# A change to a kernel

A Trainium2 kernel in raw Bass. Each change is traced through the code before it is run; then its result is given, and at the end why.

## The inputs

From the reference program:

~~~python
D_MODEL = 1024
BATCH = 1
SEQ = 512
DEPTH = 1
DEC_BATCH = 8
DEC_SEQ = 4
PAST_LEN = 1024
PAGE_SIZE = 128
A_HEADS = 8
A_DK = 128
A_DV = 128
A_CHUNK = 32
B_HEADS = 8
B_KV_HEADS = 2
B_HEAD_DIM = 128
B_GROUP = B_HEADS // B_KV_HEADS
IDX_HEADS = 4
IDX_DIM = 64
TOPK_MAX = 256
Q_BLOCK = 64
N_BUCKETS = 32
MAX_DISTANCE = 128
PEER_HEADS = 8
N_KEYS = 128
N_EXPERTS = N_KEYS * N_KEYS
PEER_DKEY = 256
PEER_HALF = PEER_DKEY // 2
PEER_TOPK = 16
PEER_BLOCK = 256
ALPHA = (2.0 * DEPTH) ** 0.25
BETA = (8.0 * DEPTH) ** -0.25
LN_EPS = 1e-5
RMS_EPS = 1e-6
IN_SIZES = (A_HEADS * A_DK, A_HEADS * A_DK, A_HEADS * A_DV, A_HEADS * A_DV,
            B_HEADS * B_HEAD_DIM, B_KV_HEADS * B_HEAD_DIM, B_KV_HEADS * B_HEAD_DIM,
            IDX_HEADS * IDX_DIM, IDX_DIM, IDX_HEADS, D_MODEL, D_MODEL)
IN_WIDTH = sum(IN_SIZES)
kernel_name = 'hybrid_hgrn2_dsa_peer_step'
F32 = jnp.float32
~~~

The reference program's inputs, by name, type and shape:

~~~text
x_prompt: float32 [1, 512, 1024]
x_sample: float32 [8, 4, 1024]
cache_k: float32 [1, 80, 128, 2, 128]
cache_v: float32 [1, 80, 128, 2, 128]
cache_kidx: float32 [1, 80, 128, 64]
state_hgrn: float32 [1, 8, 8, 128, 128]
page_table: int32 [8, 8]
c_prompt: float32 [1, 1024]
c_sample: float32 [8, 1024]
w_ada: float32 [1, 1024, 6144]
b_ada: float32 [1, 6144]
w_in: float32 [1, 1024, 8004]
lb_param: float32 [2, 1024]
a_gnorm: float32 [1, 128]
t5_table: float32 [32, 8]
w_out: float32 [1, 1024, 1024]
ln1_g: float32 [1, 1024]
ln1_b: float32 [1, 1024]
w_peer_q: float32 [1, 1024, 2048]
peer_sub_keys: float32 [1, 2, 128, 128]
peer_u: float32 [1, 16384, 1024]
peer_v: float32 [1, 16384, 1024]
ln2_g: float32 [1, 1024]
ln2_b: float32 [1, 1024]
~~~

## The kernel

This version passes the check below. Parts that the changes do not touch are left out, as marked.

~~~python
import math
from dataclasses import dataclass
from contextlib import ExitStack
import numpy as np
import concourse.bass as bass
from concourse import mybir
F32 = mybir.dt.float32
U32 = mybir.dt.uint32
I32 = mybir.dt.int32
ALU = mybir.AluOpType
ACT = mybir.ActivationFunctionType
AX = mybir.AxisListType
P = 128
D = 1024
KD = D // P
SEQ = 512
TILES = SEQ // P
NB, NS = 8, 4
ST = NB * NS
N = SEQ + ST
PAST, PAGE = 1024, 128
PAGES = PAST // PAGE
H = 8
# ... lines 24 to 32 left out
COLS = {"qa": 0, "fa": 1024, "ia": 2048, "ga": 3072, "qb": 4096, "kv": 5120, "ix": 5632, "gate_a": 5956, "gate_b": 6980}
WIN = 8004
SH1, SC1, G1, SH2, SC2, G2 = range(6)
PH, PK, TOPK = 8, 128, 16
GROUP = 2
# ... lines 38 to 41 left out
def dap(ap, offset, pattern):
    return bass.AP(ap.tensor, ap.offset + offset, pattern)
def constants():
# ... lines 45 to 50 left out
    c["ident"] = np.eye(P)
# ... lines 52 to 54 left out
    own = (s // NS == t // NS)
# ... lines 56 to 61 left out
    keep[SEQ::NS] = 0
    c["keep"] = np.tile(keep, (P, 1))
    c["ownseq"] = np.arange(ST)[:, None] // NS == np.arange(NB)[None]
# ... lines 65 to 67 left out
    key = np.concatenate([np.arange(PAST), PAST + np.arange(ST) % NS])
    oh = [(np.arange(32)[:, None] == bucket(PAST + i - key)[None]) for i in range(NS)]
    c["t5s"] = np.concatenate(oh, 0)
    row = np.arange(P)
    c["rowq"] = (row[:, None] // 32 == (row[None] // GQ) % NS)
    c["expand"] = (np.arange(ST)[:, None] == row[None] // GQ)
    c["fold"] = (row[:, None] % ST == np.arange(ST)[None])
    c["iota16"] = np.tile(np.arange(TOPK), (P, 1))
    c["iotap"] = row[:, None]
# ... lines 77 to 80 left out
    def step(self, ins, sem=None):
        sem = sem or self.chain
# ... lines 83 to 86 left out
def program(nc, a, o):
# ... lines 88 to 92 left out
    stores = {name: nc.alloc_semaphore(name) for name in ("p_out", "r_out0", "r_out1", "r_out2", "r_out3", "x_cst", "e_out")}
    stores.update({f"s_wb{i}": nc.alloc_semaphore(f"s_wb{i}") for i in range(3)})
    def sem(name):
        if name in stores:
            return stores[name]
        live.append(nc.alloc_semaphore(name))
        return live[-1]
# ... lines 100 to 110 left out
    PS = es.enter_context(nc.psum_tensor("PS", [P, 8 * 512], F32))
    def bank(i, w=512, p=P, off=0):
        return PS[0:p, 512 * i + off:512 * i + off + w]
    mod_d = nc.dram_tensor("mod_d", [1 + NB, 6 * D], F32, kind="Internal").ap()
# ... lines 115 to 122 left out
    ident = place("ident", [P, P])
# ... lines 124 to 169 left out
    def load_w_in(sp, n):
        name, off, w = chunks[n]
        src = dap(a["w_in"], COLS[name] + off, [[WIN, P], [P * WIN, KD], [1, w]])
        sp.dma_start(wb[:, n % WR, :, 0:w], src).then_inc(s_wb[n % WR], 16)
    s_c, s_x, s_id, s_ba = sem("s_c"), sem("s_x"), sem("s_id"), sem("s_ba")
    s_wa = [sem(f"s_wa{k}") for k in range(KD)]
    m_ct, m_ctready, m_ps, m_row, m_tr, m_xt, m_h, m_ha, m_chain, m_modT = (sem(f"m_{k}") for k in
        ("ct", "ctready", "ps", "row", "tr", "xt", "h", "ha", "chain", "modT"))
    groups = [slice(32 * j, 32 * j + 1 + NB) for j in range(4)]
    seq3 = lambda ap: ap.rearrange("p (b i) -> p b i", i=NS)
    with nc.Block() as block:
# ... lines 181 to 203 left out
        def _(pe):
            pe.wait_ge(s_id, 16)
            pe.wait_ge(s_c, 32)
            for k in range(KD):
                last = nc.tensor.transpose(bank(0, 9, P, 16 * k), c9[:, P * k:P * k + P], ident[0:9, 0:9])
# ... lines 209 to 221 left out
            def flips(k):
# ... lines 223 to 225 left out
                for t in range(TILES):
                    nc.tensor.transpose(bank(4 + k % 2, P, P, P * t), xt[:, t, P * k:P * k + P], ident[:, :])
                nc.tensor.transpose(bank(6 + k % 2, ST), xt[0:ST, TILES, P * k:P * k + P], ident[0:ST, 0:ST]).then_inc(m_xt, 1)
            flips(0)
            flips(1)
            for j in range(4):
                pe.wait_ge(m_row, j + 1)
                for i in range(4):
                    last = nc.tensor.transpose(bank((0, 2, 3, 1)[j], 9, P, 16 * i), modr[groups[j], 0, P * i:P * i + P], ident[groups[j], groups[j]])
# ... lines 235 to 238 left out
        def _(act):
            act.dma_start(ident[:, :], a["ident"]).then_inc(s_id, 16)
# ... lines 241 to 259 left out
        def _(dve):
# ... lines 261 to 267 left out
            c.step(nc.vector.tensor_tensor(lbp[:, :, :], lbp[:, :, :], lbm[:, 2, :].unsqueeze(1).to_broadcast([P, 2, H]), ALU.subtract), m_sm)
# ... lines 269 to 278 left out
            for j in range(4):
                src = bank((0, 2, 3, 1)[j], 64).rearrange("p (k c) -> p k c", c=16)[:, :, 0:9]
                c.step(nc.vector.tensor_copy(modT[:, 4 * j:4 * j + 4, :], src))
            c.step(nc.vector.tensor_scalar(modT[:, KD:2 * KD, :], modT[:, KD:2 * KD, :], 1.0, None, ALU.add), m_modT)
            by_seq = lambda j: modT[:, j, 1:9].unsqueeze(2).to_broadcast([P, NB, NS])
# ... lines 284 to 294 left out
    for n, (name, off, _) in enumerate(chunks):
# ... lines 296 to 301 left out
        elif name in ("qa", "fa"):
# ... lines 303 to 305 left out
    rows_of = [next(n for n, x in enumerate(chunks) if x[0] == "kv"), len(chunks) - 2, len(chunks) - 1]
# ... lines 307 to 312 left out
    unit_of = {(name, chunks[n][1] // 512, j): u for u, (n, name, j) in enumerate(units)}
    unit_of[("ix", 0, 0)] = next(u for u, x in enumerate(units) if x[1] == "ki")
# ... lines 315 to 318 left out
    with nc.Block() as block:
        @block.sync
        def _(sp):
# ... lines 322 to 326 left out
            for j, po in enumerate(("k_prompt", "v_prompt")):
# ... lines 328 to 335 left out
            for j, src, name in ((1, gb0, "gate_b"), (2, qb0, "qb"), (3, ga0, "gate_a")):
                if name == "gate_a":
                    sp.wait_ge(p_sgused, 2)
                else:
                    for half in range(2):
                        u = unit_of[(name, half, 0)]
                        sp.wait_ge(p_free[u % SLOTS], u // SLOTS + 1)
                sp.dma_start(dap(mix_d, j * P * H * N, [[2 * P, P], [P * 2 * P, H // 2], [1, 2 * P]]),
                             src[:, :, :].rearrange("p (a b) w -> p a (b w)", b=2)).then_inc(p_mix, 16)
            sp.wait_ge(p_modr, 8)
            for j in range(4):
                sp.dma_start(dap(mod_d, 512 * j, [[6 * D, 1 + NB], [2048, 3], [1, 512]]), modr[groups[j], :, :]).then_inc(p_modout, 16)
            sp.wait_ge(p_kvS, 1)
            for j, so in enumerate(("k_sample", "v_sample")):
# ... lines 350 to 363 left out
        def _(pe):
# ... lines 365 to 371 left out
            for u, (n, kind, j) in enumerate(units):
# ... lines 373 to 387 left out
                if kind == "kw":
                    pe.wait_ge(p_kiw, 1)
                    for t in range(TILES + 1):
                        m = P if t < TILES else ST
                        last = nc.tensor.transpose(bank(b0, ID + IH, m, KWCOL * t), kiw[:, P * t:P * t + m], ident[0:ID + IH, 0:ID + IH])
                    last.then_inc(p_unit, 1)
                    continue
                if kind == "sample":
                    for k in range(KD):
                        for g, c in enumerate(rows_of):
# ... lines 398 to 401 left out
                for k in range(KD):
# ... lines 403 to 406 left out
                    else:
                        m = ID + IH if kind == "ki" else P
                        lo = 256 if kind == "ki" else m * j
                        for half in range(2):
                            last = nc.tensor.matmul(bank(b0 + half, N // 2, m), w[:, lo:lo + m],
                                                    hT[:, k, N // 2 * half:N // 2 * (half + 1)], **fl)
                last.then_inc(p_unit, 1)
        def src(u, p=P, w=N):
# ... lines 415 to 420 left out
        def _(act):
            c = Counts(act, p_achain)
            for u, (n, kind, j) in enumerate(units):
                if kind not in ("qa", "ga", "fa", "gate_a", "gate_b"):
                    continue
                half = chunks[n][1] // 512
                h = 4 * half + j
                four = slice(4 * half, 4 * half + 4)
# ... lines 429 to 431 left out
                if kind == "qa":
                    nc.scalar.activation(tok2(q_s[:, h, :]), src(u), ACT.Silu).then_inc(free, 1)
                elif kind == "ga":
                    nc.scalar.activation(ga0[:, four, :], ps4, ACT.Silu).then_inc(free, 1)
                elif kind == "fa":
                    nc.scalar.activation(tok2(sn_s[:, h, :]), src(u), ACT.Sigmoid, scale=-1.0).then_inc(free, 1)
                elif kind == "gate_b":
                    nc.scalar.activation(gb0[:, four, :], ps4, ACT.Sigmoid).then_inc(free, 1)
                else:
                    nc.scalar.activation(sg[:, half, :, :], ps4, ACT.Sigmoid).then_inc(p_sg, 1)
                    act.wait_ge(p_sg, half + 1)
                    act.sem_inc(free, 1)
        @block.vector
        def _(dve):
            c = Counts(dve, p_chain)
            for u, (n, kind, j) in enumerate(units):
# ... lines 448 to 454 left out
                half = chunks[n][1] // 512
                free = p_free[u % SLOTS]
                if kind == "gate_a":
                    v = unit_of[("ga", half, 0)]
                    dve.wait_ge(p_free[v % SLOTS], v // SLOTS + 1)
                    dve.wait_ge(p_sg, half + 1)
                    four = ga0[:, 4 * half:4 * half + 4, :]
                    nc.vector.tensor_tensor(four, four, sg[:, half, :, :], ALU.mult).then_inc(p_sgused, 1)
                    continue
                dve.wait_ge(p_unit, u + 1)
                if kind == "qb":
                    nc.vector.tensor_scalar(qb0[:, 4 * half:4 * half + 4, :], bank(2 * (u % SLOTS)).rearrange("p (h t) -> p h t", t=P),
                                            float(P) ** -0.5, None, ALU.mult).then_inc(free, 1)
                elif kind == "qi":
                    nc.vector.tensor_copy(tok2(qi_s[:, j, :]), src(u)).then_inc(free, 1)
                elif kind == "ki":
                    c.step(nc.vector.tensor_copy(tok2(kiw[:, :]), src(u, ID + IH)), p_kiw)
                    nc.vector.tensor_copy(tok2(ki_s[0:ID, :]), src(u, ID)).then_inc(free, 1)
                elif kind == "ia":
                    nc.vector.tensor_copy(v_s[:, j, 512 * half:512 * half + 512], src(u, P, 512)).then_inc(free, 1)
                elif kind == "kv":
                    c.step(nc.vector.tensor_copy(kv_s[:, j, :], src(u, P, 512)), p_kvdone)
# ... lines 477 to 528 left out
    def recurrence(r, buf, banks, mg_out, head0, carried):
# ... lines 530 to 544 left out
        def keys_out(act, n):
            act.wait_ge(r["kdp"], n + 1)
            nc.scalar.activation(buf(n).kd[:, :, :], bank(banks(n)[0]).rearrange("p (i k) -> p i k", k=P), ACT.Copy).then_inc(r["kdt"], 1)
# ... lines 548 to 556 left out
        def decay(dve, c, n):
# ... lines 558 to 560 left out
            c.step(nc.vector.tensor_tensor(runs(b.ab), runs(b.bc)[:, :, CH - 1:CH].to_broadcast([P, NCH, CH]), runs(b.bc), ALU.subtract), r["d"])
        def scaled(dve, c, n):
            b, h = buf(n), head0(n)
            c.step(nc.vector.tensor_tensor(b.sn, b.sn, lbm[:, 1, h:h + 4].unsqueeze(2).to_broadcast([P, 4, P]), ALU.mult))
# ... lines 565 to 569 left out
        def masked(dve, c, n):
            shape = [P, 4, P // CH, CH]
            dve.wait_ge(r["kdp"], n + 1)
            c.step(nc.vector.tensor_tensor(buf(n).scm[:, :].rearrange("p (i c s) -> p i c s", c=P // CH, s=CH),
                                           bank(banks(n)[1], P).rearrange("p (i s) -> p i s", s=CH).unsqueeze(2).to_broadcast(shape),
                                           cmask[:, :].rearrange("p (c s) -> p c s", s=CH).unsqueeze(1).to_broadcast(shape), ALU.mult), r["scm"])
# ... lines 576 to 591 left out
        def scores(pe, n):
# ... lines 593 to 599 left out
            for i in range(4):
                last = nc.tensor.transpose(bank(A, P, P, P * i), b.ab[:, P * i:P * i + P], ident[:, :])
# ... lines 602 to 650 left out
    def first_buffers(g):
# ... lines 652 to 654 left out
        ab, bc, eb, ke = (one(name, i) for i, name in enumerate(("ab", "bc", "eb", "ke")))
# ... lines 656 to 668 left out
    by_seq = lambda ap: ap.rearrange("p (b t) -> p b t", t=NS)
# ... lines 670 to 675 left out
    with nc.Block() as block:
        @block.sync
        def _(sp):
# ... lines 679 to 698 left out
            for t in range(1, TILES):
                for j, src in enumerate((q_s, sn_s)):
                    sp.dma_start(dap(rec_d, (2 * (t - 1) + j) * P * H * P, [[H * P, P], [P, H], [1, P]]), src[:, :, P * t:P * t + P]).then_inc(r_spill, 16)
# ... lines 702 to 736 left out
        def _(pool):
            pool.wait_ge(r_own, 16)
            for h in range(H):
                if h >= 2:
                    pool.wait_ge(q_dss, 2 * (h - 1))
                nc.gpsimd.tensor_tensor(vm[:, h % 2, :, :], v_s[0:ST, TILES, P * h:P * h + P].unsqueeze(1).to_broadcast([ST, NB, P]),
                                        ownseq[:, :].unsqueeze(2).to_broadcast([ST, NB, P]), ALU.mult).then_inc(q_vm, 1)
        @block.scalar
        def _(act):
# ... lines 746 to 758 left out
            def queries(d):
# ... lines 760 to 765 left out
                nc.scalar.activation(main, bank(late_bank(d), 3 * P).rearrange("p (t w) -> p t w", w=P), ACT.Copy, scale=sc).then_inc(l_ev, 1)
                at = 6 * P + ST * i
                nc.scalar.activation(lstage[:, e % 3, at:at + ST], bank(late_bank(d), ST, P, 3 * P), ACT.Copy, scale=sc).then_inc(l_ev, 1)
# ... lines 769 to 774 left out
            nc.scalar.activation(kdS[:, :, :], PS[0:ST, 512 * 5:512 * 7].rearrange("p (h k) -> p h k", k=P), ACT.Copy).then_inc(q_kdt, 1)
# ... lines 776 to 789 left out
        def _(dve):
            c = Counts(dve, r_chain)
            dve.wait_ge(r_in, 32)
            c.step(nc.vector.tensor_copy(by_head(keepS[:, :]), keep[:, SEQ:N].unsqueeze(1).to_broadcast([P, H, ST])))
# ... lines 794 to 798 left out
            c.step(nc.vector.tensor_tensor(by_seq(abS[:, :]), by_seq(bcS[:, :])[:, :, NS - 1:NS].to_broadcast([P, H * NB, NS]), by_seq(bcS[:, :]),
                                           ALU.subtract), q_d)
            rec.scaled(dve, c, 1)
            c.step(nc.vector.tensor_tensor(snS, snS, lbm[:, 1, :].unsqueeze(2).to_broadcast([P, H, ST]), ALU.mult))
# ... lines 803 to 809 left out
            def sample(h):
# ... lines 811 to 814 left out
                last = by_seq(ebS[:, ST * h:ST * h + ST])[:, :, NS - 1:NS].to_broadcast([P, NB, P])
# ... lines 816 to 823 left out
            c.step(nc.vector.tensor_tensor(by_head(scmS[:, :]), by_head(bank(7, H * ST, ST, 256)), smask[:, :].unsqueeze(1).to_broadcast([ST, H, ST]), ALU.mult), q_scm)
# ... lines 825 to 834 left out
        def _(pe):
# ... lines 836 to 854 left out
            for h in range(H):
                last = nc.tensor.transpose(bank(5, P, ST, P * h), abS[:, ST * h:ST * h + ST], ident[:, :])
# ... lines 857 to 872 left out
            def sample_outputs(h):
                pe.wait_ge(r_s0[h % 4], 16 * (h // 4 + 1))
                nc.tensor.matmul(bank(7, ST, P, ST * h), v_s[0:ST, TILES, P * h:P * h + P], scmS[:, ST * h:ST * h + ST], start=True, stop=False)
                for b in range(NB):
                    last = nc.tensor.matmul(bank(7, NS, P, ST * h + NS * b), s0[:, h % 4, b, :], qS[:, h, NS * b:NS * b + NS],
# ... lines 878 to 907 left out
    JALL = TILES * PH * TOPK + JS
    NG = JALL // GROUP
    PT = PH * TOPK
    GT = PT // GROUP
    HT = GT // 2
    GS = P // ST
    DR = 8
    widths = [P * (t + 1) for t in range(TILES)]
    rowsof = lambda t: P if t < TILES else ST
    SPAN = lambda b0, lo, hi, p=P: PS[0:p, 512 * b0 + lo:512 * b0 + hi]
# ... lines 918 to 929 left out
    i16 = fresh("i16", [P, 2 * PH, TOPK], U32)
    w16 = fresh("w16", [P, 2 * PH, TOPK])
    vrows = fresh("vrows", [P, 512])
# ... lines 933 to 956 left out
    cand = cf("cand", [P, PH, TOPK * TOPK])
    oneh = sb("oneh", [P, PT, TOPK], F32, where["cf"])
    vec2 = sb("vec2", [P, 3, D], F32, where["cf"])
    i16f = cf("i16f", [P, 2 * PH, TOPK])
# ... lines 961 to 965 left out
    zs = cf("zs", [P, 2, PH])
# ... lines 967 to 1054 left out
    u_vec, u_x, u_yr, u_var, u_std, u_xn, u_one, u_h2, u_tr, u_h2T, u_qc, u_s, u_sc, u_top, u_xst, u_hst, u_pch = (sem(f"u_{k}") for k in
# ... lines 1056 to 1058 left out
    e_sp, e_ir = sem("e_sp"), sem("e_ir")
    e_dot, e_act, e_wts, e_dg, e_vdone, e_ff, e_var, e_std, e_fin, e_out, e_ids, e_g, e_ex, e_gn, e_egs, e_fl = (sem(f"e_{k}") for k in
        ("dot", "act", "wts", "dg", "vdone", "ff", "var", "std", "fin", "out", "ids", "g", "ex", "gn", "egs", "fl"))
    s_in, s_w, s_pad0, s_pad, s_qp, s_new, s_ixm, s_relS, s_relw, s_fold, s_foldr, s_sels, s_sl, s_max, s_exp, s_norm, s_tr, s_spT, s_merge = (
        sem(f"s_{k}") for k in ("in", "w", "pad0", "pad", "qp", "new", "ixm", "relS", "relw", "fold", "foldr", "sels", "sl", "max",
                                "exp", "norm", "tr", "spT", "merge"))
    s_kx = [sem(f"s_kx{i}") for i in range(NB)]
    s_kv = [sem(f"s_kv{i}") for i in range(3)]
    s_kvu, s_t5 = sem("s_kvu"), sem("s_t5")
    kv_slot = lambda n: kv2 if n % 3 == 2 else kvr[:, n % 3, :, :]
    key_slot = lambda b: kxa[:, b, :, :] if b < NB // 2 else kxb[:, b - NB // 2, :, :]
    z_ga, t_ga, b_ht, b_ev, b_mul = (sem(f"{k}") for k in ("z_ga", "t_ga", "b_ht", "b_ev", "b_mul"))
    b_sp = [sem(f"b_sp{i}") for i in range(3)]
# ... lines 1072 to 1077 stand in the diff
    E0 = D0 // 2
    spilled = [e for e in range(E0, PAIRS) if not is_raw(e)]
    nth_spill = {e: sum(1 for x in spilled if x % 3 == e % 3 and x <= e) for e in spilled}
    nth_mul = {e: (e - PAIRS // 2) // 2 + 1 for e in range(PAIRS // 2, PAIRS)}
    def late_chunk(d):
        e = d // 2
        if e < PAIRS // 2:
            return d
        return 16 + 8 * (e % 2) + 2 * ((e - PAIRS // 2) // 2) + d % 2
# ... lines 1087 to 1094 left out
    def put(first, per, *steps):
        for i, s in enumerate(steps):
            beats[first + int(i / per)].append(s)
# ... lines 1098 to 1103 left out
    def tile_steps(t):
        idx = [("idx", t, h) for h in range(IH)] if t else []
        tops = [("top", t, r) for r in range(KSEL_P // 8)] if t else []
        return idx, tops + [("sel", t, 0)], [("y", t, c) for c in range(KD)], [("query", t, n) for n in range(2 * PH + 2)]
# ... lines 1108 to 1111 left out
    for n, st_ in enumerate(q0):
# ... lines 1113 to 1120 left out
    put(-1, 1e9, *s0_, *att(0), *y0, *norms(0), ("flip", 0, 0), ("h2r", 0, 0), ("h2r", 1, 0), *mixed_in, ("rec", 0, 0), *tail0,
        ("spread", 0, 0), ("spread", 0, 1), ("rec", 1, 0))
    put(0, 0.8, *lates)
    REC_AT = ((-1, 0), (-1, 1), (34, 36), (45, 50), (73, 83), (92, 97))
    for t, b in ((1, 10), (2, 52), (3, 106)):
        ix, tp, ys, qs = tile_steps(t)
        for n in (2 * t - 2, 2 * t - 1):
            if t > 1:
                put(REC_AT[n][0], 1, ("rec", n, 0))
            put(REC_AT[n][1], 1, *[("rec", n, k) for k in range(1, 10)])
        put(b, 2, *ix)
        b1 = b + 2
        put(b1, 2 if t == 1 else 2, *tp)
        b2 = b1 + 9
        put(b2, 1 if t == 1 else 0.75, *att(t))
        b3 = b2 + (7 if t == 1 else 9)
        put(b3, 1.5 if t == 1 else 1, *ys)
        b4 = b3 + (6 if t == 1 else 8)
        put(b4, 1, *norms(t))
        b5 = b4 + (4 if t == 1 else 5)
        put(b5, 1, ("flip", t, 0))
        put(b5 + 1, 1.5 if t == 1 else 1, *qs)
        b6 = b5 + (13 if t == 1 else 19)
        put(b6, 2 if t == 1 else 1, *picks(t))
        b7 = b6 + (5 if t == 1 else 9)
        put(b7, 1, ("spread", t, 0), ("spread", t, 1))
        put(max(b5 + 2, GT * t - HT + 1), 1, ("h2r", 2 * t, 0))
        put(32 * (2 * t) + 2, 1, ("h2r", 2 * t + 1, 0))
    S = 162
    put(S, 1, ("sset", 0, 0))
    put(S + 8, 1, *[("six", b, 0) for b in range(NB)])
    put(S + 16, 1, ("sset", 1, 0), ("smid", 0, 0), ("smid", 1, 0), ("smid", 2, 0))
    put(S + 20, 1.5, *[("stop", r, 0) for r in range(KSEL_S // 8)])
    put(S + 26, 0.5, *[("sk", b, 0) for b in range(NB)])
    put(S + 43, 1, ("smask", 0, 0), ("smax", 0, 0), ("snorm", 0, 0), ("sflip", 0, 0))
    put(S + 48, 0.7, *[("sv", b, 0) for b in range(NB)])
    put(S + 61, 1, ("smerge", 0, 0))
    put(S + 62, 2, *[("y", TILES, c) for c in range(KD)])
    put(S + 66, 1, *norms(TILES))
    put(S + 70, 1, ("flip", TILES, 0))
    put(S + 71, 2, *[("query", TILES, n) for n in range(2 * PH + 2)])
    put(S + 80, 1, ("ssearch", 0, 0))
# ... lines 1163 to 1169 stand in the diff
                if kind in ("y", "late") or kind == "query" and k < 2 * PH]
    early_w = [s for s in beats[-1][:beats[-1].index(("rec", 0, 0))] if s[0] in ("y", "late") or s[0] == "query" and s[2] < 2 * PH]
    use_at, slot_at, nth_at, before = {}, {}, {}, {}
    held, uses, nxt = [None] * WRING, [0] * WRING, 0
    for n, piece in enumerate(pieces_w):
        if piece[0] == "y" and piece[2] == 0 or n == len(early_w):
            nxt = 0
        use_at[piece], slot_at[piece], before[piece] = n, nxt, held[nxt]
        uses[nxt] += 1
# ... lines 1179 to 1185 left out
    with nc.Block() as block:
        @block.sync
        def _(sp):
            for dst, name in ((causal, "causal"), (fold2, "fold"), (iota16, "iota16")):
                sp.dma_start(dst[:, :], a[name]).then_inc(z_in, 16)
            sp.dma_start(skT[:, :, :], a["sub_keys_t"]).then_inc(z_in, 16)
            for i in range(6):
                lo = (1 + NB) * i
                sp.dma_start(vrows[lo:lo + 1 + NB, :], dap(mod_d, G1 * D + 512 * i, [[6 * D, 1 + NB], [1, 512]])).then_inc(z_v, 16)
# ... lines 1195 to 1200 stand in the diff
                sp.dma_start(dst.rearrange("p (a b) w -> p a (b w)", b=2),
                             dap(mix_d, j * P * H * N + t * P * H * P, [[2 * w, P], [P * 2 * w, H // 2], [1, 2 * w]])).then_inc(s, 16)
            def tile_loads(t):
                w = widths[t]
                sp.dma_start(bt[:, :, SEQ - w:SEQ], dap(t5x_d, P - 1 + SEQ - w, [[H * 640 - 1, P], [640, H], [1, w]])).then_inc(z_bt, 16)
                mixed(qbt[:, :, :], 2, t, z_q)
                if t == 0:
                    mixed(mgt[:, :, :], 0, t, z_ga)
                mixed(gbt[:, :, :], 3, t, z_ga)
            def chunk(piece):
# ... lines 1211 to 1214 left out
                if kind == "late":
                    src = dap(a["w_late"], late_chunk(k) * P * KD * P, [[KD * P, P], [P, KD], [1, P]])
                else:
                    src = dap(a["w_oq"], (k if kind == "y" else KD + k) * P * KD * P, [[KD * P, P], [P, KD], [1, P]])
                sp.dma_start(wr[i][:, :, :], src).then_inc(w_in[i], 16)
# ... lines 1220 to 1234 left out
            def vectors(t):
                r = rowsof(t)
                src = dap(a["x_prompt"], P * t * D, [[D, P], [1, D]]) if t < TILES else dap(a["x_sample"], 0, [[D, ST], [1, D]])
                if t >= 2:
                    sp.wait_ge(e_out, 16 * (t - 1))
                sp.dma_start(x1p[0:r, t % 2, :], src).then_inc(u_x, 16)
            def rows_out(t):
                r = rowsof(t)
# ... lines 1243 to 1277 left out
            def key_pages(b):
                for g in range(PAGES):
                    src = a["cache_ix"][bass.ds(page(b, g), 1)].rearrange("o d p -> (o d) p")
                    half = g // (PAGES // 2)
                    sp.dma_start(key_slot(b)[ID * half:ID * half + ID, g % (PAGES // 2), :], src).then_inc(s_kx[b], 16)
            def pages(n):
                for g in range(PAGES):
                    if n < NB:
                        src = a["cache_kt"][bass.ds(page(n, g), 1)].rearrange("o d g p -> (o d) (g p)")
                    else:
                        src = a["cache_v"][0, bass.ds(page(n - NB, g), 1)].rearrange("o p g d -> (o p) (g d)")
                    sp.dma_start(kv_slot(n)[:, g, :], src).then_inc(s_kv[n % 3], 16)
# ... lines 1290 to 1294 left out
            for i in range(NS):
# ... lines 1296 to 1322 left out
            sp.wait_ge(e_out, 16 * (TILES + 1))
        @block.gpsimd
        def _(pool):
            c = Counts(pool, u_pch)
            table = dap(a["peer_uv"], 0, [[2 * D, PK * PK], [1, 2 * D]])
            def gathers(q):
                for j in jobs_of(q):
                    t, m, g = place_of(j)
                    if j % PT == 0 and t < TILES:
                        pool.wait_ge(e_ir, t + 1)
# ... lines 1333 to 1356 left out
        def _(pe):
            def values(q):
                for half in range(2):
                    for j in jobs_of(q):
                        t, m, g = place_of(j)
                        last_m = (PT // GS if t < TILES else JS) - 1
                        if half == 0:
# ... lines 1364 to 1367 left out
                        at = 512 * (6 + half)
                        row = ST * ((g + 2 * half) % GS)
                        mm = nc.tensor.matmul(PS[row:row + ST, at:at + 512], dg[:, j % DR, :],
                                              uv[j % RING][:, D + 512 * half:D + 512 * half + 512], start=m == 0, stop=m == last_m)
                        if half == 1:
# ... lines 1373 to 1375 left out
                if h == 0:
                    pe.wait_ge(z_q, 16 * (t + 1))
                    if t == 0:
                        pe.wait_ge(z_knc, 2)
                    else:
                        pe.wait_ge(t_rel, IH * t)
                if n >= 2:
                    pe.wait_ge(t_add, n - 1)
                nc.tensor.matmul(bank(n % 2, widths[t]), qbt[:, h, :], kTp[:, h // GQ, 0:widths[t]], start=True, stop=True).then_inc(t_lg, 1)
# ... lines 1385 to 1390 stand in the diff
                    last = nc.tensor.transpose(bank(2 + n % 2, P, P, P * s), pw[:, n % 4, P * s:P * s + P], ident[:, :])
                last.then_inc(t_tr, 1)
            def weighted(n):
                t, h = n // H, n % H
                pe.wait_ge(t_pT, n + 1)
                if h % GQ == 0 and n >= 2 * GQ:
                    pe.wait_ge(t_merge, n // GQ - 1)
                for s in range(t + 1):
                    last = nc.tensor.matmul(bank(4 + (n // GQ) % 2, P, P, P * (h % GQ)), kv_s[:, s, 256 + P * (h // GQ):256 + P * (h // GQ) + P],
# ... lines 1400 to 1423 left out
            def project(t, c):
                r = rowsof(t)
# ... lines 1426 to 1430 left out
                for k in range(KD):
                    lhs = mgt[:, k, :] if t < TILES else mgS[:, k, :]
                    last = nc.tensor.matmul(SPAN(0, P * c, P * c + P, r), lhs, w[:, k, :], start=k == 0, stop=k == KD - 1)
                last.then_inc(w_use, 1)
            def spread_row(t, j, b0):
                r = rowsof(t)
                for half in range(2):
                    if j >= 3:
                        row = 6 * (1 + NB) + 2 * (j - 3) + half
                        lhs = ident[0:VR, row:row + 1].to_broadcast([VR, r])
                    elif t < TILES:
                        row = (1 + NB) * (2 * j + half)
                        lhs = ident[0:VR, row:row + 1].to_broadcast([VR, P])
                    else:
                        pe.wait_ge(u_sel, 1)
# ... lines 1446 to 1455 stand in the diff
                    pe.wait_ge(u_yr, t + 1)
                    spread_row(t, 2, 0)
                    spread_row(t, 4, 2)
                elif k == 3:
                    pe.wait_ge(u_gd, t + 1)
                    spread_row(t, 1, 4)
            def flip_rows(t):
                r = rowsof(t)
                pe.wait_ge(u_h2, t + 1)
                for k in range(KD):
                    last = nc.tensor.transpose(SPAN(4, P * k, P * k + r), h2[0:r, P * k:P * k + P], ident[0:r, 0:r])
                last.then_inc(u_tr, 1)
            def query(t, n):
                r = rowsof(t)
                if n < 2 * PH:
                    if n == 0:
                        pe.wait_ge(u_h2T, t + 1)
                    if n >= 2:
                        pe.wait_ge(u_qc, 2 * PH * t + n - 1)
# ... lines 1475 to 1481 left out
                if 0 <= m < 2 * PH:
                    pe.wait_ge(u_qc, 2 * PH * t + m + 1)
                    if t < TILES:
                        if m >= 2:
                            pe.wait_ge(u_sc, 2 * PH * t + m - 1)
                        nc.tensor.matmul(bank(2 + m % 2, PK), qT[:, m % 2, :], skT[:, m % 2, :], start=True, stop=True).then_inc(u_s, 1)
                    else:
                        g, slot = (m // 2) // 2, 2 * ((m // 2) % 2) + m % 2
                        nc.tensor.matmul(PS[ST * g:ST * g + ST, 512 * 2 + PK * slot:512 * 2 + PK * slot + PK], qT[:, m % 2, 0:ST],
                                         skT[:, m % 2, :], start=True, stop=True).then_inc(u_s, 1)
            def index_keys(b):
# ... lines 1493 to 1498 stand in the diff
                    lo = ID * half
                    last = nc.tensor.matmul(bank(half), qipad[lo:lo + ID, b, :, :], key_slot(b)[lo:lo + ID, :, :], start=b == 0, stop=b == NB - 1)
                last.then_inc(s_ixm, 1)
            cols = lambda g, lo, hi: SPAN(0, lo, hi) if g == 0 else SPAN(3, lo, hi) if lo < PAST else SPAN(2, 480, 512)
            def sample_keys(b):
                if b == 0:
                    pe.wait_ge(s_foldr, 1)
                    pe.wait_ge(s_t5, 16)
                    for g in range(2):
# ... lines 1508 to 1511 left out
                for g in range(2):
                    for i, (lo, hi) in enumerate(pieces[0:2]):
# ... lines 1514 to 1527 left out
            def step(kind, t, k):
# ... lines 1529 to 1540 left out
                elif kind == "rec" and k == 4:
                    tile = rec_tile(t)
                    if tile == 1:
                        pe.wait_ge(u_qc, 2 * PH)
                        pe.wait_ge(e_ir, 1)
# ... lines 1546 to 1559 left out
                elif kind == "late":
                    late(k)
                elif kind == "y":
                    project(t, k)
                elif kind == "norm":
                    norm_rows(t, k)
                elif kind == "spread" and k == 0:
                    pe.wait_ge(e_gn, t + 1)
                    for g in range(GS):
                        for s in range(GS):
# ... lines 1570 to 1575 stand in the diff
                    query(t, k)
                elif kind == "six":
                    index_keys(t)
                elif kind == "smid" and t == 1:
                    pe.wait_ge(s_relw, 1)
                    for lo, hi in pieces:
                        last = nc.tensor.matmul(SPAN(3, lo, hi, ST), fold2[:, :], rels[:, lo:hi], start=True, stop=True)
                    last.then_inc(s_fold, 1)
                elif kind == "sk":
                    sample_keys(t)
# ... lines 1586 to 1591 left out
                elif kind == "sflip":
                    for g in range(2):
                        pe.wait_ge(s_norm, g + 1)
                        past, new = (0, PAST) if g == 0 else (ST, 0)
                        for s in range(PAGES):
                            nc.tensor.transpose(SPAN(3 * g, P * s, P * s + P), ps_s[:, g, past + P * s:past + P * s + P], ident[:, :])
                        nc.tensor.transpose(bank(2 + 3 * g, P, ST), ps_s[:, g, new:new + ST], ident[:, :]).then_inc(s_tr, 1)
                elif kind == "sv":
                    sample_values(t)
            for g in range(2):
                for t in range(TILES):
                    nc.tensor.transpose(bank(2 + 2 * g, P, P, P * t), kv_s[:, t, P * g:P * g + P], ident[:, :])
                last = nc.tensor.transpose(bank(3 + 2 * g, ST), kv_s[0:ST, TILES, P * g:P * g + P], ident[0:ST, 0:ST])
# ... lines 1605 to 1611 left out
        def _(act):
            def activations(q):
                t = q // GT
                if q == 0:
                    act.wait_ge(z_in, 16 * 5)
                if q % GT == 0 and t < TILES:
                    act.wait_ge(e_ir, t + 1)
                elif q % GT == 0:
                    act.wait_ge(e_gn, TILES + 1)
# ... lines 1621 to 1623 left out
                for j in jobs_of(q):
# ... lines 1625 to 1627 left out
                    nc.scalar.activation(wts[:, q % 2, j % GROUP:j % GROUP + 1], acts[:, q % 2, j % GROUP:j % GROUP + 1],
                                         ACT.Copy, scale=w).then_inc(e_wts, 1)
                for j in jobs_of(q):
# ... lines 1631 to 1633 left out
                    nc.scalar.activation(dg[:, j % DR, :], fold2[:, :], ACT.Copy, scale=wts[:, q % 2, j % GROUP:j % GROUP + 1]).then_inc(e_dg, 1)
# ... lines 1635 to 1641 left out
            def flipped(n):
# ... lines 1643 to 1646 left out
                nc.scalar.activation(pT[:, n % 2, 0:widths[t]], bank(2 + n % 2, widths[t]), ACT.Copy).then_inc(t_pT, 1)
            def query(t, n):
                r = rowsof(t)
                if n < 2 * PH:
                    act.wait_ge(w_use, use_at[("query", t, n)] + 1)
                    if n >= 2:
                        act.wait_ge(u_s, 2 * PH * t + n - 1)
                    nc.scalar.activation(qT[:, n % 2, 0:r], bank(n % 2, r), ACT.Copy).then_inc(u_qc, 1)
                m = n - 1
                if 0 <= m < 2 * PH and t < TILES:
                    act.wait_ge(u_s, 2 * PH * t + m + 1)
                    if m >= 2:
                        act.wait_ge(u_top, 2 * PH * t + m - 1)
                    nc.scalar.activation(s_r[:, m % 2, :], bank(2 + m % 2, PK), ACT.Copy).then_inc(u_sc, 1)
                if n == 2 * PH and t == TILES:
                    act.wait_ge(u_s, 2 * PH * (t + 1))
                    nc.scalar.activation(s_smp[:, :, :], bank(2).rearrange("p (s k) -> p s k", k=PK), ACT.Copy).then_inc(u_sc, 1)
            def late(d):
# ... lines 1665 to 1673 left out
                fn, sc = (ACT.Copy, float(P) ** -0.5) if e < 4 else (ACT.Silu if is_silu(e) else ACT.Sigmoid, 1.0)
# ... lines 1675 to 1678 left out
            def recur(n, k):
                t, g, b = rec_tile(n), n % 2, rec_buf(n)
                if k == 0:
# ... lines 1682 to 1688 left out
                    elif n == 1:
                        act.wait_ge(e_gn, 1)
# ... lines 1691 to 1694 left out
                    for j, dst in enumerate((b.q, b.sn)):
# ... lines 1696 to 1714 left out
            def step(kind, t, k):
# ... lines 1716 to 1736 left out
                elif kind == "norm" and k == 1:
                    r = rowsof(t)
                    act.wait_ge(u_var, t + 1)
                    nc.scalar.activation(mv[0:r, 3:4], mv[0:r, 2:3], ACT.Sqrt).then_inc(u_std, 1)
                elif kind == "flip":
                    r = rowsof(t)
                    act.wait_ge(u_tr, t + 1)
                    nc.scalar.activation(h2T[:, :, 0:r], SPAN(4, 0, D).rearrange("p (k t) -> p k t", t=P)[:, :, 0:r], ACT.Copy).then_inc(u_h2T, 1)
# ... lines 1745 to 1749 left out
                    nc.scalar.activation(cols, cols, ACT.Exp).then_inc(e_ex, 1)
                elif kind == "h2r":
                    tt, hf = t // 2, t % 2
                    act.wait_ge(u_hst, 16 * (tt + 1))
                    if t >= 2:
                        act.wait_ge(e_dot, GROUP * HT * (t - 1))
                    for s in range(GS):
                        if tt < TILES:
                            act.dma_start(h2r[ST * s:ST * s + ST, t % 2, :, :],
# ... lines 1759 to 1775 stand in the diff
                    nc.scalar.activation(mv2[0:r, 3:4], mv2[0:r, 2:3], ACT.Sqrt).then_inc(e_std, 1)
                elif kind == "fin" and k == 4:
                    act.wait_ge(e_fin, t + 1)
                    dst = dap(o["y_prompt"], P * t * D, [[D, P], [1, D]]) if t < TILES else dap(o["y_sample"], 0, [[D, ST], [1, D]])
                    act.dma_start(dst, x1p[0:rowsof(t), t % 2, :]).then_inc(e_out, 16)
                elif kind == "smid" and t == 0:
                    act.wait_ge(s_ixm, NB)
                    nc.scalar.activation(rels[:, :], SPAN(0, 0, TW), ACT.Relu, scale=ID ** -0.5).then_inc(s_relS, 1)
                elif kind == "smax":
# ... lines 1785 to 1788 left out
                elif kind == "sflip":
                    for g in range(2):
                        act.wait_ge(s_tr, g + 1)
                        nc.scalar.activation(pTs[:, g, 0:PAGES, :], SPAN(3 * g, 0, PAST).rearrange("p (s r) -> p s r", r=P), ACT.Copy)
                        nc.scalar.activation(pTs[0:ST, g, PAGES, :], bank(2 + 3 * g, P, ST), ACT.Copy).then_inc(s_spT, 1)
# ... lines 1794 to 1799 left out
        def _(dve):
# ... lines 1801 to 1851 left out
            def norm(t, k):
                r = rowsof(t)
                x, y = x1p[0:r, t % 2, :], SPAN(0, 0, D, r)
                if k == 0:
# ... lines 1856 to 1858 left out
                    c.step(nc.vector.tensor_copy(h2[0:r, :], SPAN(2, 0, D, r)))
# ... lines 1860 to 1867 left out
                elif k == 2:
# ... lines 1869 to 1871 left out
                    c.step(nc.vector.tensor_tensor(x, x, SPAN(4, 0, D, r), ALU.mult), u_gd)
                else:
                    dve.wait_ge(u_bc, 5 * t + 4)
                    c.step(nc.vector.tensor_tensor(x, x, SPAN(2, 0, D, r), ALU.add), u_xn)
                    c.step(nc.vector.scalar_tensor_tensor(h2[0:r, :], SPAN(0, 0, D, r), 1.0, x, ALU.add, ALU.mult))
                    dve.wait_ge(u_bc, 5 * t + 5)
                    c.step(nc.vector.tensor_tensor(h2[0:r, :], h2[0:r, :], SPAN(4, 0, D, r), ALU.add), u_h2)
            def top16(vals, idx, src):
                c.step(nc.vector.max(vals[:, 0:8], src))
                c.step(nc.vector.max_index(idx[:, 0:8], vals[:, 0:8], src))
                c.step(nc.vector.match_replace(pk[:, :], vals[:, 0:8], src, MARK))
                c.step(nc.vector.max(vals[:, 8:16], pk[:, :]))
                c.step(nc.vector.max_index(idx[:, 8:16], vals[:, 8:16], pk[:, :]), u_top)
            def best_pairs(t, h):
# ... lines 1886 to 1888 left out
                c.step(nc.vector.tensor_tensor(cand[:, h, :].rearrange("p (a b) -> p a b", b=TOPK),
                                               val[:, 0, :].unsqueeze(2).to_broadcast(shape), val[:, 1, :].unsqueeze(1).to_broadcast(shape), ALU.add))
# ... lines 1891 to 1896 left out
            def choose(t, k):
                nh = PH if t < TILES else 2
# ... lines 1899 to 1905 left out
                elif k <= 6:
# ... lines 1907 to 1910 left out
                    if k % 3 == 1:
                        c.step(nc.vector.tensor_tensor(one, posf[:, j, 0:ne].unsqueeze(2).to_broadcast([P, ne, TOPK]),
                                                       iota16[:, :].unsqueeze(1).to_broadcast([P, ne, TOPK]), ALU.is_equal))
                    elif k % 3 == 2:
                        c.step(nc.vector.tensor_tensor(one4, one4, idf.unsqueeze(2).to_broadcast([P, nh, TOPK, TOPK]), ALU.mult))
                    else:
                        c.step(nc.vector.tensor_reduce(pick[:, j, 0:ne], one, AX.X, ALU.add))
                elif k == 7:
# ... lines 1919 to 1921 left out
                    c.step(nc.vector.scalar_tensor_tensor(ids, pick[:, 0, 0:ne], float(PK), pick[:, 1, 0:ne], ALU.mult, ALU.add), e_ids)
                    c.step(nc.vector.tensor_tensor(g3, top3, top3[:, :, 0:1].to_broadcast([P, nh, TOPK]), ALU.subtract), e_g)
                else:
                    dve.wait_ge(e_ex, t + 1)
                    c.step(nc.vector.tensor_reduce(zs[:, 0, 0:nh], g3, AX.X, ALU.add))
                    c.step(nc.vector.reciprocal(zs[:, 1, 0:nh], zs[:, 0, 0:nh]))
                    c.step(nc.vector.tensor_tensor(g3, g3, zs[:, 1, 0:nh].unsqueeze(2).to_broadcast([P, nh, TOPK]), ALU.mult), e_gn)
            def finish(t, k):
                r = rowsof(t)
# ... lines 1931 to 1937 stand in the diff
                    n = min(r, P // 2)
                    parts = [(0, r, 0)] + [(lo, lo + n, 1) for lo in range(0, r, n)]
                    for i, (lo, hi, half) in enumerate(parts):
                        at = (lo + P // 2 * half) % P
                        cols = slice(512 * half, 512 * half + 512)
                        ff = PS[at:at + hi - lo, 512 * (6 + half):512 * (7 + half)]
                        xs = x1p[lo:hi, t % 2, cols]
                        if t == TILES:
                            c.step(nc.vector.tensor_tensor(ff, ff, vec2[lo:hi, 2, cols], ALU.mult))
# ... lines 1947 to 1953 left out
                elif k == 2:
                    dve.wait_ge(e_std, t + 1)
                    c.step(nc.vector.tensor_scalar(x, x, mv2[0:r, 0:1], mv2[0:r, 3:4], ALU.subtract, ALU.mult))
                    c.step(nc.vector.tensor_tensor(x, x, vec2[0:r, 0, :], ALU.mult))
                elif k == 3:
                    c.step(nc.vector.tensor_tensor(x, x, vec2[0:r, 1, :], ALU.add), e_fin)
            def sample_setup(k):
                if k == 0:
                    dve.wait_ge(s_pad0, 1)
                    for b in range(NB):
                        for e in range(2):
                            c.step(nc.vector.tensor_copy(qipad[0:ID, b, e:IH:2, NS * b:NS * b + NS],
                                                         qi_s[ID * e:ID * e + ID, :, SEQ + NS * b:SEQ + NS * b + NS]))
# ... lines 1967 to 1969 left out
                dve.wait_ge(s_in, 16 * (1 + NS + 3 + 3))
                c.step(nc.vector.tensor_tensor(mgS[:, :, :], mgS[:, :, :], gaS[:, :, :], ALU.mult))
                qv = lambda g, b0, b1: qbS[:, GQ * g:GQ * g + GQ, NS * b0:NS * b1].rearrange("p r t -> p t r")
                for g in range(2):
# ... lines 1974 to 1976 left out
                    c.step(nc.vector.tensor_tensor(tbias[:, g, :].rearrange("p (t r) -> p t r", r=GQ), rowq[:, :].rearrange("p (t r) -> p t r", r=GQ),
                                                   tab[:, GQ * g:GQ * g + GQ].unsqueeze(1).to_broadcast([P, ST, GQ]), ALU.mult))
            def step(kind, t, k):
# ... lines 1980 to 2020 left out
                elif kind == "y" and t == TILES and k == KD - 1:
                    rows = ident[0:VR, 0:6 * (1 + NB)].rearrange("p (j c) -> p j c", c=1 + NB)[:, :, 1:1 + NB]
                    c.step(nc.vector.tensor_copy(seqsel[0:VR, 0:6 * ST].rearrange("p (j b i) -> p j b i", b=NB, i=NS),
                                                 rows.unsqueeze(3).to_broadcast([VR, 6, NB, NS])), u_sel)
                elif kind == "norm":
                    norm(t, k)
                elif kind == "query" and t < TILES and k >= 2:
                    m = k - 2
                    dve.wait_ge(u_sc, 2 * PH * t + m + 1)
# ... lines 2030 to 2032 left out
                elif kind == "ssearch":
                    dve.wait_ge(u_sc, 2 * PH * TILES + 1)
# ... lines 2035 to 2040 left out
                elif kind == "spread" and k == 0:
# ... lines 2042 to 2046 left out
                    c.step(nc.vector.tensor_copy(gater[:, t % 2, :].rearrange("p (g m) -> p g m", m=ST), both[:, :, 1, :]), e_ir)
# ... lines 2048 to 2055 left out
                elif kind == "smid" and t == 2:
                    dve.wait_ge(s_fold, 1)
                    c.step(nc.vector.tensor_scalar(sels[:, :], SPAN(3, 0, TW, ST), IH ** -0.5, None, ALU.mult), s_foldr)
# ... lines 2059 to 2081 left out
            for g in range(2):
                c.step(nc.vector.tensor_copy(kTp[:, g, :], SPAN(2 + 2 * g, 0, N)), z_knc)
            for q in range(-1, NG + 1):
                if q >= GT and q % GT == 0:
                    finish(q // GT - 1, 0)
# ... lines 2087 to 2091 left out
_INS = ["x_prompt", "x_sample", "cache_kt", "cache_v", "cache_ix", "state_hgrn", "page_table", "c_prompt", "c_sample",
        "w_ada", "b_ada", "w_in", "lb_param", "a_gnorm", "t5_table", "w_oq", "w_late", "ln1_g", "ln1_b", "sub_keys_t",
        "peer_uv", "ln2_g", "ln2_b"]
_OUTS = {"y_prompt": (1, SEQ, D), "y_sample": (NB, NS, D), "k_prompt": (1, 1, SEQ, 2, P), "v_prompt": (1, 1, SEQ, 2, P),
         "kidx_prompt": (1, 1, SEQ, ID), "s_prompt": (1, 1, H, P, P), "k_sample": (1, NB, NS, 2, P),
         "v_sample": (1, NB, NS, 2, P), "kidx_sample": (1, NB, NS, ID), "s_sample": (1, NB, H, P, P)}
# ... lines 2098 to 2119 left out
~~~

## The check

Each version is built for the chip and then run in the instruction-level simulator with its race detector on. The run must end, and the outputs must be finite and agree with the reference within bounds. A version can fail by a data race, a semaphore race, a deadlock, NaN or inf, wrong values, a read of memory that it has not written, or a refusal by the build. The simulator fills memory that was never written with NaN and refuses most reads of bytes that still belong to an earlier tile. The race detector takes semaphore waits and drains, with what follows from them, as order. Queue order serves between TensorE's matmuls and transposes, except in the row-tile case below; on another engine it does not order a compute instruction's write after an earlier compute instruction's read, whatever the distance. It also counts as data races, when nothing orders them, two engines on one PSUM bank and 32-partition quadrant, reads included; two matmuls from different row tiles of one tiling mode into one bank and quadrant; and two Pool instructions in which different Q7 cores both read or both write the same 16 partitions, the cores being counted from each operand's start partition. A wait on an engine's compute instruction covers its earlier compute instructions. Most reads of SBUF or PSUM bytes last written under another tensor's name are refused, padding included.

## Change 1, to the kernel above

~~~diff
--- before.py
+++ after.py
@@ -1072,6 +1072,8 @@
     z_v, u_bc, u_gd, u_sel = (sem(k) for k in ("z_v", "u_bc", "u_gd", "u_sel"))
     seqsel = qT[:, :, :].rearrange("p a b -> p (a b)")
     VR = 6 * (1 + NB) + 4
+    VF = VR + 6
+    e_fv, e_fs = sem("e_fv"), sem("e_fs")
     PAIRS = LATE // 2
     is_raw = lambda e: e >= PAIRS // 2 and e % 2 == 1
     is_silu = lambda e: e >= PAIRS // 2 and e % 2 == 0
@@ -1163,7 +1165,7 @@
     put(S + 81, 2, *picks(TILES))
     put(S + 75, 1, ("h2r", 2 * TILES, 0))
     for t in range(TILES):
-        put(GT * (t + 1) - 3, 1, ("fload", t, 0))
+        put((58, 114, 168, 249)[t], 1.5, *[("fload", t, j) for j in range(3)])
         put(GT * (t + 1), 1, *[("fin", t, k) for k in range(5)])
     put(NG, 1e9, ("fload", TILES, 0), *[("fin", TILES, k) for k in range(5)])
     pieces_w = [(kind, t, k) for q in range(-1, NG + 1) for kind, t, k in beats[q]
@@ -1195,6 +1197,9 @@
             for i, name in enumerate(("ln1_g", "ln1_b")):
                 lo = 6 * (1 + NB) + 2 * i
                 sp.dma_start(vrows[lo:lo + 2, :], dap(a[name], 0, [[512, 2], [1, 512]])).then_inc(z_v, 16)
+            for i, src in enumerate((dap(a["ln2_g"], 0, [[512, 2], [1, 512]]), dap(a["ln2_b"], 0, [[512, 2], [1, 512]]),
+                                     dap(mod_d, G2 * D, [[512, 2], [1, 512]]))):
+                sp.dma_start(vrows[VR + 2 * i:VR + 2 * i + 2, :], src).then_inc(z_v, 16)
             sp.dma_start(ptab[:, :], dap(a["page_table"], 0, [[0, P], [1, NB * PAGES]])).then_inc(z_in, 16)
             def mixed(dst, j, t, s):
                 w = rowsof(t)
@@ -1385,6 +1390,8 @@
             def flip(n):
                 t = n // H
                 pe.wait_ge(t_norm, n + 1)
+                if n % H == 0 and t >= 2:
+                    pe.wait_ge(e_fv, 3 * (t - 1))
                 if n >= 2:
                     pe.wait_ge(t_pT, n - 1)
                 for s in range(t + 1):
@@ -1446,10 +1453,21 @@
                         lhs = seqsel[0:VR, ST * (2 * j + half):ST * (2 * j + half) + ST]
                     last = nc.tensor.matmul(SPAN(b0, 512 * half, 512 * half + 512, r), lhs, vrows[0:VR, :], start=True, stop=True)
                 last.then_inc(u_bc, 1)
+            def last_norm_row(t, j):
+                if j == 0 and t < TILES - 1:
+                    pe.wait_ge(e_ir, t + 2)
+                elif j == 0:
+                    pe.wait_ge(u_sc, 2 * PH * TILES + 1)
+                else:
+                    pe.wait_ge(e_fv, 3 * t + j)
+                for half in range(2):
+                    row = VR + 2 * j + half
+                    last = nc.tensor.matmul(bank(2 + half), ident[0:VF, row:row + 1].to_broadcast([VF, P]), vrows[0:VF, :], start=True, stop=True)
+                last.then_inc(e_fl, 1)
             def norm_rows(t, k):
                 if k == 0:
                     if t == 0:
-                        pe.wait_ge(z_v, 16 * 8)
+                        pe.wait_ge(z_v, 16 * 11)
                     spread_row(t, 0, 2)
                     spread_row(t, 3, 4)
                 elif k == 1:
@@ -1493,6 +1511,7 @@
                 if b == 0:
                     pe.wait_ge(s_pad, 2)
                     pe.wait_ge(s_qp, 16)
+                    pe.wait_ge(e_fv, 3 * (TILES - 1))
                     nc.tensor.matmul(bank(2, ST), qiall[:, :], ki_s[0:ID, SEQ:N], start=True, stop=True)
                 pe.wait_ge(s_kx[b], 128)
                 for half in range(2):
@@ -1570,6 +1589,8 @@
                             last = nc.tensor.matmul(PS[ST * s:ST * s + ST, 1024 + 2 * ST * g:1024 + 2 * ST * g + 2 * ST],
                                                     ident[:, ST * g:ST * g + ST], eg[:, :, ST * s:ST * s + ST], start=True, stop=True)
                     last.then_inc(e_sp, 1)
+                elif kind == "fload" and t < TILES:
+                    last_norm_row(t, k)
                 elif kind == "flip":
                     flip_rows(t)
                 elif kind == "query":
@@ -1759,17 +1780,17 @@
                                           dap(h2_d, (P * tt + 2 * ST * hf) * D, [[D, ST], [ST * D, 2], [1, D]])).then_inc(e_hr[t % 2], 16)
                         else:
                             act.dma_start(h2r[ST * s:ST * s + ST, t % 2, 0, :], dap(h2_d, SEQ * D, [[D, ST], [1, D]])).then_inc(e_hr[t % 2], 16)
+                elif kind == "fload" and t < TILES:
+                    if k == 0:
+                        act.wait_ge(e_gn, t + 2)
+                        if t >= 1:
+                            act.wait_ge(e_fin, t)
+                    act.wait_ge(e_fl, 3 * t + k + 1)
+                    nc.scalar.activation(vec2[:, k, :], SPAN(2, 0, D), ACT.Copy).then_inc(e_fv, 1)
                 elif kind == "fload":
-                    r = rowsof(t)
-                    act.wait_ge(e_gn, min(t + 2, TILES + 1))
-                    if t >= 1:
-                        act.wait_ge(e_out, 16 * t)
-                    if t < TILES:
-                        for j, v in enumerate((dap(a["ln2_g"], 0, [[0, P], [1, D]]), dap(a["ln2_b"], 0, [[0, P], [1, D]]), dap(mod_d, G2 * D, [[0, P], [1, D]]))):
-                            act.dma_start(vec2[:, j, :], v).then_inc(e_fl, 16)
-                    else:
-                        for b in range(NB):
-                            act.dma_start(vec2[NS * b:NS * b + NS, 2, :], dap(mod_d, (1 + b) * 6 * D + G2 * D, [[0, NS], [1, D]])).then_inc(e_fl, 16)
+                    act.wait_ge(e_fin, t)
+                    for b in range(NB):
+                        act.dma_start(vec2[NS * b:NS * b + NS, 2, :], dap(mod_d, (1 + b) * 6 * D + G2 * D, [[0, NS], [1, D]])).then_inc(e_fs, 16)
                 elif kind == "fin" and k == 1:
                     r = rowsof(t)
                     act.wait_ge(e_var, t + 1)
@@ -1931,7 +1952,9 @@
                 x = x1p[0:r, t % 2, :]
                 if k == 0:
                     dve.wait_ge(e_vdone, min(PT * (t + 1), JALL))
-                    dve.wait_ge(e_fl, 48 * (t + 1) if t < TILES else 48 * TILES + 16 * NB)
+                    dve.wait_ge(e_fv, 3 * min(t + 1, TILES))
+                    if t == TILES:
+                        dve.wait_ge(e_fs, 16 * NB)
                     if t < TILES:
                         ff = SPAN(6, 0, D)
                         c.step(nc.vector.tensor_tensor(ff, ff, vec2[:, 2, :], ALU.mult))
~~~

### Trace

1. The hunks in order.
   - Adds `VF = VR + 6` and the semaphores `e_fv`, `e_fs`. `VR` is 6·9+4 = 58, so `VF` is 64.
   - Prompt `fload` becomes three steps per tile, from beats 58, 114, 168 and 249 at 1.5 per beat.
   - SP writes `vrows` rows 58..63 from `ln2_g`, `ln2_b` and `mod_d` at `G2`, on `z_v`.
   - `flip` waits on `e_fv` at the first head of tiles 2 and 3 (banks 2, 3).
   - `last_norm_row` on PE spreads one vector into banks 2 and 3 and increments `e_fl`. The `z_v` wait goes from 16·8 to 16·11.
   - `index_keys(0)` waits for `e_fv` 9 (bank 2).
   - PE dispatches prompt `fload`.
   - ACT copies banks 2 and 3 into `vec2`. The sample load moves to `e_fs`, and the `e_out` waits become `e_fin`.
   - DVE's `finish` waits on `e_fv` and `e_fs`.

2. Rows of `vrows`. The old rows end at 6·9 + 2·1 + 2 = 58. The new pairs go to 58–59, 60–61 and 62–63, each 512 wide, so rows 0..63 are all written under the name `vrows`, which is `[P, 512]`. `z_v` gets 6 + 2 + 3 = 11 increments of 16, and `pe.wait_ge(z_v, 16 * 11)` waits for all of them. That wait is in `norm_rows(0, 0)` at beat −1, and PE runs it before any `last_norm_row`. `mod_d` row 0 is the prompt row (1+NB rows, `modr[groups[j]]`), and the G1 loads read the same tensor. The old `fload` also took offset `G2 * D` in row 0, so the values agree.

3. The matmul. `lhs = ident[0:64, row:row+1].to_broadcast([64, P])` gives K = 64, M = 128; `rhs = vrows[0:64, :]` has 512 columns, one fp32 bank. The one-hot column selects row `VR + 2j + half`, and half 0 goes to bank 2, half 1 to bank 3. `SPAN(2, 0, D)` therefore holds vector j in order: 0 = gain, 1 = bias, 2 = G2. `finish` reads `vec2[:, 2]` as the gate, 0 as the multiplier and 1 as the addend. `start=True` on each bank clears that bank alone, and each is a complete group. Legal and right.

4. Beats. The three steps land at b, b, b+1 (int(0), int(0.67), int(1.33)): 58/58/59, 114/114/115, 168/168/169, 249/249/250. `fin` starts at 64, 128, 192 and 256, all later.
   Tile 1: b=10, b1=12, b2=21, b3=28, b4=34, b5=38, b6=51, b7=56.
   Tile 2: b=52, b2=63, b3=72, b4=80, b5=85, b6=104, b7=113.
   Tile 3: b=106, b2=117, b3=126, b4=134, b5=139, b6=158, b7=167.
   So `e_ir` 2, 3, 4 comes at beats 56, 113, 167, before 58, 114, 168.

5. Can a prior user of banks 2 and 3 still be reading at `fload(0, 0)`? Query scores of tile 1 are copied out by ACT, and DVE takes them in `top16` before its picks. The `spread` result in bank 2 is read by DVE, ending in the `gater` copy that increments `e_ir`. DVE's steps are chained, so `e_ir` 2 covers both. The `idx` work of tile 2 stands at 52–53 and its `top` steps begin at 54, before DVE's spread at 56, so it is covered if DVE consumes it there; its banks are left out. The same holds for tile 3 (106–108 against 113). Closed by `pe.wait_ge(e_ir, t + 2)`, except for the recurrence in step 7.

6. Next users. After 59 comes attention of tile 2 at 63, where `flip(16)` waits for `e_fv` 3·1 = 3. After 115 comes tile 3 at 117, where `flip(24)` waits for 6. After 169, `six` at 170 waits for 9 before `bank(2, ST)`. Between the j steps, `pe.wait_ge(e_fv, 3 * t + j)` holds the next write until ACT has read. For t = 3, `u_sc` 65 is the copy of sample scores out of bank 2; bank 3's last earlier read is the sample norm, which precedes `u_h2`, the flip and the query. After 250 no printed step takes banks 2 or 3. Ordered.

7. Recurrences: n = 3 runs `put(50, 1, ...)` for k = 1..9, beats 50..58, so k = 9 shares beat 58 with `fload(0)`. Does it hold bank 2 or 3 then? Its banks are left out. `spread(1)` at 56 writes bank 2 with only an `e_gn` wait printed, and queries of tile 1 use banks 0..3 in beats 39..50 while n = 2 runs 36..44, which suggests other banks. n = 5 ends at 105, well before 114. The question stays partly open.

8. `vec2` shares bytes with `cand` and `oneh`. ACT waits for `e_gn` t+2, the last step of `choose(t + 1)`, and for t ≥ 1 also `e_fin` t, after the last DVE read of the previous `vec2`. All of `[:, k, :]` is written on 128 partitions under the right name. The next overwrite is `best_pairs` of tile t + 2 (the samples for t = 2), ahead of `choose(t + 2)`: beats 89, 143 and 242 for t = 0, 1, 2, after `fin` at 64–68, 128–132 and 192–196 in DVE's order. For t = 3, picks of samples start at 243, two per beat; `e_gn` 5 holds ACT at 249 until they are done. Closed.

9. The dropped `e_out` waits. They ordered the store's read of `x1p`, not `vec2`; `vectors` keeps its own `sp.wait_ge(e_out, ...)`. `e_fin` is met before the store is issued, and `vec2` is read only by `finish`. Nothing is lost.

10. Sample path. `fload(TILES)` waits for `e_fin` 4 (beat 259, before NG). DVE had waited for `e_fv` 12 before that finish, so ACT's write of `vec2[:, 2]` is ordered before the DMAs. Eight DMAs give `e_fs` 128 = `16 * NB`, the value waited for. Rows 0 and 1 of `vec2` remain from tile 3's load, made after the sample picks.

11. Deadlock. PE at (t, 1) waits for ACT's (t, 0), which waits for PE's (t, 0) `e_fl` 3t+1, earlier on PE's queue, and for DVE's `e_gn` and `e_fin` from earlier beats. DVE at beat 64 waits for `e_fv` 3 from beat 59. `flip(16)` waits for `e_fv` 3 from beats that PE has already passed. No cycle. `e_fl` totals 12 PE increments, one at a time; `e_fv` totals 12 by ACT, matching `3 * min(t + 1, TILES)` = 12 at the end. Each is incremented only by compute instructions of a single engine, so no semaphore race.

12. Operands. ACT reading PSUM banks 2–3 into SBUF is legal by the Trainium skill's PSUM page, and that page's bank × quadrant rule is met by the waits in steps 5 and 6. No new tile is placed; two semaphores are added to a set whose total is not printed.

13. Weighing: the riskiest access is the write of banks 2 and 3 at beat 58. `e_ir` closes it against queries and spread, and `e_fv` closes the later side. The remaining risk is an unprinted holder of those banks, the recurrence at beat 58 above all, which would show as a PSUM data race. No printed line shows a fault, so a pass is forecast.

Verdict before the run: it passes the check (chance of passing: 77 in 100).

### Result

The version passed the check. It also gave the right result on a Trainium2 chip.

## Why change 1 passed

A near version deadlocked:

~~~text
DeadlockException: Deadlock detected!
simulate(): machine quiescent with 29 timeline(s) still parked — deadlock:
  Core 0: PE waits for ACT, ACT waits for PE.
  Core 0: PE is stuck at I-11386 (Matmult, kernel.py:1515): e_fv (Sem243) is 8 and must be >= 9. ACT I-15559 (Activation, kernel.py:1789) would add 1, but ACT is stuck at it; 3 more instructions would add to it.
  Core 0: ACT is stuck at I-15559
~~~

From that version to this one:

~~~diff
--- before.py
+++ after.py
@@ -1166,5 +1166,5 @@
     put(S + 75, 1, ("h2r", 2 * TILES, 0))
     for t in range(TILES):
-        put((58, 114, 168, 249)[t], 1, *[("fload", t, j) for j in range(3)])
+        put((58, 114, 168, 249)[t], 1.5, *[("fload", t, j) for j in range(3)])
         put(GT * (t + 1), 1, *[("fin", t, k) for k in range(5)])
     put(NG, 1e9, ("fload", TILES, 0), *[("fin", TILES, k) for k in range(5)])
~~~

The riskiest place is the order on PE's queue between the third vector of tile 2 and `index_keys(0)`. Both use bank 2, so `index_keys` waits with `pe.wait_ge(e_fv, 3 * (TILES - 1))`, that is for 9. The ninth increment comes from ACT's copy for `("fload", 2, 2)`, and that copy waits for `e_fl` 9 from a PE matmul. PE runs in program order, so this matmul must precede the wait.

With `put(..., 1.5, ...)` the three steps of tile 2 fall in beats 168, 168 and 169. `("six", 0, 0)` stands at S + 8 = 170, so the chain closes.

With 1 per beat they fall in 168, 169 and 170. In beat 170 `six` comes first, because its `put` runs before the loop that puts `fload`. PE then waits for 9 with the count at 3·2 + 2 = 8, exactly as printed: "e_fv (Sem243) is 8 and must be >= 9", with ACT I-15559 stuck. The message does not print ACT's own wait; `act.wait_ge(e_fl, 3 * t + k + 1)` is likely it.

The other tiles have room: 58, 58, 59 before attention at 63, and 114, 114, 115 before 117. The deciding rule comes from the code's beat lists; the message confirms it.

The trace in hindsight. The forecast was right. Steps 4, 6 and 11 decided it: step 4's beats put the last vector of tile 2 in 169, step 6 sets `six` at 170 behind the wait for 9, and step 11 finds no cycle. Step 11 tests the wait at `flip(16)` by name but not the one at `six`, which has the smallest margin, one beat; the numbers for it stand in steps 4 and 6. Steps 5 and 7 rested on left-out lines about the banks of `idx` and the recurrence. The pass settles the doubt at beat 58 in the simulator: no race was met there. The correct result on the chip is a separate run. The semaphore total left open in step 12 was accepted by the build.

To carry over. Where a beat table places producer steps whose results a later step on the same in-order engine waits for, compute the last producer's beat, and if it equals the consumer's, check which `put` comes first.
